# A change to a kernel

A Trainium2 kernel in Tile. Each change is traced through the code before it is run; then its result is given, and at the end why.

## The inputs

From the reference program:

~~~python
D_MODEL = 1024
BATCH = 1
SEQ = 1024
DEPTH = 1
CHUNK = 64
N_BRANCH = 4
D_MIX = 512
LRU_BLOCKS = 8
LRU_BLOCK = D_MIX // LRU_BLOCKS
LRU_CONV = 4
LRU_C = 8.0
SCONV_WIDTH = 3
RWKV_HEAD = 64
RWKV_HEADS = D_MIX // RWKV_HEAD
DECAY_LORA = 64
ICLR_LORA = 64
GATE_LORA = 128
GN_EPS = RWKV_HEAD * 1e-5
ATT_HEAD = 64
ATT_HEADS = D_MIX // ATT_HEAD
LEFT_CHUNKS = 8
BAND = (LEFT_CHUNKS + 1) * CHUNK
REL_CLIP = 128
NEG_INF = -1e30
D_FF = 4 * D_MODEL
D_PLE = 256
ALPHA = (2 * DEPTH) ** 0.25
BETA = (8 * DEPTH) ** -0.25
LN_EPS = 1e-5
COLS_A = 2 * D_MIX
COLS_B = 3 * D_MIX
COLS_C = 3 * D_MIX + DECAY_LORA + ICLR_LORA + GATE_LORA
COLS_D = 3 * D_MIX
IN_COLS = COLS_A + COLS_B + COLS_C + COLS_D
IN_SPLITS = (COLS_A, COLS_A + COLS_B, COLS_A + COLS_B + COLS_C)
RWKV_SPLITS = (D_MIX, 2 * D_MIX, 3 * D_MIX, 3 * D_MIX + DECAY_LORA, 3 * D_MIX + DECAY_LORA + ICLR_LORA)
kernel_name = 'hybrid_gated_streaming_encoder'
_first_inputs = setup_inputs
~~~

The reference program's inputs, by name, type and shape:

~~~text
x: float32 [1, 1024, 1024]
p: float32 [1, 1, 1024, 256]
w_in: float32 [1, 1024, 5888]
lru_conv_w: float32 [1, 4, 512]
lru_conv_b: float32 [1, 512]
lru_wr: float32 [1, 8, 64, 64]
lru_br: float32 [1, 512]
lru_wi: float32 [1, 8, 64, 64]
lru_bi: float32 [1, 512]
lru_lambda: float32 [1, 512]
sconv_w: float32 [1, 3, 512]
rwkv_mu: float32 [1, 1792]
rwkv_w0: float32 [1, 512]
rwkv_w2: float32 [1, 64, 512]
rwkv_a0: float32 [1, 512]
rwkv_a2: float32 [1, 64, 512]
rwkv_g2: float32 [1, 128, 512]
rwkv_k_k: float32 [1, 512]
rwkv_k_a: float32 [1, 512]
rwkv_r_k: float32 [1, 8, 64]
rwkv_gn_g: float32 [1, 512]
rwkv_gn_b: float32 [1, 512]
rel_bias: float32 [8, 257]
w_branch: float32 [1, 4, 512, 1024]
w_gate: float32 [1, 4, 1024, 1024]
b_gate: float32 [1, 4, 1024]
w_out: float32 [1, 1024, 1024]
ln1_g: float32 [1, 1024]
ln1_b: float32 [1, 1024]
w_ff1: float32 [1, 1024, 4096]
w_ff2: float32 [1, 4096, 1024]
w_ple: float32 [1, 256, 1024]
w_ple_gate: float32 [1, 1024, 1024]
b_ple_gate: float32 [1, 1024]
ln2_g: float32 [1, 1024]
ln2_b: float32 [1, 1024]
~~~

## The kernel

This version passes the check below. Parts that the changes do not touch are left out, as marked.

~~~python
import math
from contextlib import ExitStack
import numpy as np
import concourse.bass as bass
import concourse.tile as tile
from concourse import mybir
from concourse._compat import with_exitstack
F32 = mybir.dt.float32
F32R = mybir.dt.float32r
AF = mybir.ActivationFunctionType
ALU = mybir.AluOpType
AX = mybir.AxisListType
PSUM = bass.MemoryType.PSUM
DRAM = bass.MemoryType.DRAM
EH = 0.5 * math.exp(-0.5)
GN_EPS = 64e-5
LN_EPS = 1e-5
ALPHA = 2 ** 0.25
SQ2PI = math.sqrt(2.0 / math.pi)
def consts_np():
    P = 128
    i = np.arange(P)
    r, c = i[:, None], i[None, :]
    c64 = c[:, :64]
    strict, incl = (r % 64) < c64, (r % 64) <= c64
    lv = [(((r // (2 * z)) == (c // (2 * z))) & ((r // z) == (c // z) + 1))[:, (np.arange(P) // z) % 2 == 0] for z in (1, 2, 4, 8, 16, 32)]
    ones = (r // 64) == (c // 64)
    d1 = np.zeros((P, 260))
    d1[:, ::65] = 1
    return np.concatenate([np.eye(P), strict, incl] + lv + [ones, d1], 1).astype(np.float32)
C_A, C_Q, C_LV = 0, 64, 128
C_ON = C_LV + 384
C_D1 = C_ON + 128
C_N = C_D1 + 260
PB = {"g": 2, "r0": 1, "r1": 1, "q": 2, "o": 1, "s": 1}
class Rwkv:
    PTAG = {"pt": "r", "py": "r", "p12": "r", "po": "o", "px": "s", "pss": "s", "pp": "s", "py2": "s"}
    BUFS = {t: 2 for t in ("ar", "bk", "bkT", "AA", "Qs", "TTf", "W", "SV", "bv", "D", "zt", "gn", "wm")}
    BUFS["gg"] = 3
    ALT = ("YT", "Y", "Yo")
    def __init__(s, nc, pool, psum, ident, cst, pv, zs, ys):
        s.nc, s.pool, s.psum, s.ident, s.cst, s.pv, s.zs, s.ys = nc, pool, psum, ident, cst, pv, zs, ys
    def col(s, name, j):
        return s.pv[:, PVI[name], j:j + 1]
    def setup(s, cpool):
        nc, pv = s.nc, s.pv
        s.dec = cpool.tile([128, 4, 65], F32, name="dec")
        s.inv = cpool.tile([128, 4, 65], F32, name="inv")
        nc.gpsimd.memset(s.dec, 0.0)
        nc.gpsimd.memset(s.inv, 0.0)
        s.P = [cpool.tile([128, 2, 128], F32, name=f"P{i}") for i in range(3)]
        s.idr = cpool.tile([128, 128], F32R, name="idr")
        nc.scalar.activation(s.idr, s.ident, AF.Copy)
        s.nh = cpool.tile([128, 4], F32, name="nh4")
        nc.gpsimd.memset(s.nh, -0.5)
        s.cb = cpool.tile([128, 2], F32, name="cb")
        nc.vector.memset(s.cb[:, 0:1], -EH)
        nc.vector.memset(s.cb[:, 1:2], EH)
        s.ka = cpool.tile([128, 2, 4], F32, name="ka")
        nc.vector.tensor_scalar(s.ka[:, 0, :], pv[:, PVI['k_a'], :], 0.5, None, op0=ALU.mult)
        nc.vector.tensor_scalar(s.ka[:, 1, :], pv[:, PVI['k_a'], :], -0.5, 1.0, op0=ALU.mult, op1=ALU.add)
    def start_half(s, hf):
        for t in s.P:
            s.nc.gpsimd.memset(t, 0.0)
        s.ip = 0
    def unit(s, hf, b):
        nc, cst, ident = s.nc, s.cst, s.ident
        V, A, G, T, SY = nc.vector, nc.scalar, nc.gpsimd, nc.tensor, nc.sync
        u = f"_{hf}_{b}"
        j0 = 2 * hf
        def ps(n, w=512):
            tag = s.PTAG.get(n, "q")
            if tag == "r":
                tag += str(b % 2)
            return s.psum.tile([128, w], F32, tag=tag, name=n + u, bufs=PB[tag])
        def st(n, shape, tag=None, dt=F32):
            tag = tag or n
            if tag in s.ALT:
                tag += str(b % 2)
            return s.pool.tile(shape, dt, tag="rw_" + tag, name=n + u, bufs=s.BUFS.get(tag, 1))
        def fl(x):
            return x.rearrange("p a b -> p (a b)")
        def heads(x):
            return x.rearrange("p (h n) -> p h n", h=4)
# ... lines 85 to 98 left out
        D = st("D", [128, 4, 65])
        I = st("I", [128, 4, 65])
# ... lines 101 to 104 left out
        V.tensor_tensor_scan(fl(D), fl(dec), d1, 0.0, op0=ALU.mult, op1=ALU.add)
        V.tensor_tensor_scan(fl(I), fl(inv), d1, 0.0, op0=ALU.mult, op1=ALU.add)
        def ch(x):
            return x.rearrange("p a (c n) -> p a c n", c=2)
        def pc(x):
            return x.rearrange("p (a c) n -> p a c n", c=2)
        kk = st("kk", [128, 2, 128])
# ... lines 112 to 118 left out
        rows = (slice(64, 128), slice(0, 64))
# ... lines 120 to 129 left out
        V.tensor_tensor(km, km, k, op=ALU.mult)
        b2 = st("b2", [128, 2, 128], "tmp")
        V.scalar_tensor_tensor(b2, ta, 1.0, kk, op0=ALU.add, op1=ALU.mult)
# ... lines 133 to 147 left out
        AA = st("AA", [128, 4, 2, 64])
        Qs = st("Qs", [128, 4, 2, 64])
        mQ = cst[:, None, None, C_Q:C_Q + 64].to_broadcast((128, 2, 2, 64))
        q2 = [ps("pq"), ps("pq")]
# ... lines 152 to 169 left out
        SV = st("SV", [128, 2, 256])
# ... lines 171 to 179 left out
        W = st("W", [128, 256])
        A.activation(W, pw, AF.Copy)
        YT = st("YT", [128, 4, 128], dt=F32R)
        V.tensor_tensor(YT, Af, cst[:, None, C_ON:C_ON + 128].to_broadcast((128, 4, 128)), op=ALU.mult)
        Y = st("Y", [128, 4, 128], dt=F32R)
        def transposed(dst, src, n):
            p = ps("pt")
            for h in range(4):
                T.transpose(p[:, h * 128:h * 128 + 128], src.bitcast(F32)[:, h, :], ident)
            A.activation(dst, heads(p), AF.Copy)
        transposed(Y, YT, 0)
        for li in range(6):
# ... lines 192 to 199 left out
            p1 = ps("py", 256)
# ... lines 201 to 203 left out
            YT = st("YT", [128, 4, 128], dt=F32R)
            transposed(YT, Y, 1 + li)
        Tn, TN = Y, YT
        pr = ps("py")
# ... lines 208 to 210 left out
        R = st("R", [128, 4, 128], dt=F32R)
        V.tensor_tensor(R, heads(pr), Tn.bitcast(F32), op=ALU.subtract)
# ... lines 213 to 216 left out
        V.tensor_tensor(TTf, heads(pcr), TN.bitcast(F32), op=ALU.add)
        X = st("X", [128, 256])
        po = ps("po", 256)
        for c in range(2):
# ... lines 221 to 223 left out
            PD = st("PD", [128, 2, 128])
# ... lines 225 to 234 left out
            pp = ps("pp", 256)
# ... lines 236 to 263 left out
        G.tensor_tensor(y, y, bv, op=ALU.add)
        G.tensor_tensor(y, y, gg, op=ALU.mult)
        SY.dma_start(s.ys[j0:j0 + 2, :, tok].rearrange("t p n -> p t n"), y)
        return mark.ins
PV = ['w0', 'a0', 'k_k', 'k_a', 'r_k', 'gn_g', 'gn_b', 'cw0', 'cw1', 'cw2', 'cw3', 'cb', 'br', 'bi', 'lam', 'sw0', 'sw1', 'sw2']
PVI = {n: i for i, n in enumerate(PV)}
W_A, W_B, W_C, W_D = 0, 8, 20, 34
HP = 3000
LAG = 2
NO = 5
NZ = 10
NB = 3
SK = 0
LO = 2
L0 = 3
N0 = 4
NOB = 6
DP = 2
PF = 4
NG = 14
NH = 8
NA = 1.6
class Gemm:
    def __init__(s, nc, wpool, psum):
        s.nc = nc
        s.wpool = wpool
        s.psum = psum
    def split(s, src, hi, lo):
        s.nc.scalar.activation(hi, src, AF.Copy)
        s.nc.vector.tensor_tensor(lo, src, hi.bitcast(F32), op=ALU.subtract)
    def load(s, dram, n, name, whole=False):
        r = []
        wf = s.wpool.tile([128, n], F32, tag="wf", name="wf" + name, padded_shape=[128, 1024], bufs=2)
        s.nc.sync.dma_start(wf, dram)
        for c in range(0, n, 512):
            wh = s.wpool.tile([128, 512], F32R, tag="wh", name=f"wh{name}{c}")
            wl = s.wpool.tile([128, 512], F32R, tag="wl", name=f"wl{name}{c}")
            s.split(wf[:, c:c + 512], wh, wl)
            r += [(wh[:, k:k + 128], wl[:, k:k + 128]) for k in range(0, 512, 128)] if not whole else [(wh, wl)]
        return r
    def acc(s, ps, terms, first=True, last=True):
        n = len(terms)
        mm = s.nc.tensor.matmul
        for i, (lh, ll, rh, rl) in enumerate(terms):
            mm(ps, lh, rh, start=first and i == 0, stop=False)
            mm(ps, lh, rl, start=False, stop=False)
            mm(ps, ll, rh, start=False, stop=last and i == n - 1)
@with_exitstack
def trunk(ctx, tc, xT, xn, pT, w_in, w_gate, w_branch, w_out, w_ff1, w_ff2, w_ple, w_pg,
          pvd, mud, bgd, lrud, lora, biasd, b256, rows, cstd, mskd, out):
    nc = tc.nc
    V, A, G, T, SY = nc.vector, nc.scalar, nc.gpsimd, nc.tensor, nc.sync
    cp = ctx.enter_context(tc.tile_pool(name="cp", bufs=1))
    dr = ctx.enter_context(tc.tile_pool(name="dr", bufs=1, space=DRAM))
    wp = ctx.enter_context(tc.tile_pool(name="wp", bufs=3))
    psum = ctx.enter_context(tc.tile_pool(name="psum", bufs=2, space=PSUM))
    bp = ctx.enter_context(tc.tile_pool(name="bp", bufs=1))
    tp = ctx.enter_context(tc.tile_pool(name="tp", bufs=4))
    gm = Gemm(nc, wp, psum)
    def tmp(name):
        return tp.tile([128, 512], F32, tag="tmp", name=name)
    def ps(tag, name, w=512):
        return psum.tile([128, w], F32, tag=tag, name=name, bufs=PB[tag])
    zs = dr.tile([2, 12, 128, 1024], F32, name="zs")
    zw = dr.tile([128, 1024], F32, name="zw")
    qkv = dr.tile([3, 4, 128, 1024], F32, name="qkv")
    gsd = dr.tile([32, 128, 1024], F32, name="gsd")
    ysd = [dr.tile([4, 128, 1024], F32, name=f"ys{n}") for n in range(4)]
    xs = []
    def gemm_x(w, name, tag="g"):
        w = gm.load(w, 1024, name)
        for h in range(2):
            p = ps(tag, f"g{name}{h}")
            sl = slice(h * 512, h * 512 + 512)
            gm.acc(p, [w[k] + (xs[k][0][:, sl], xs[k][1][:, sl]) for k in range(8)])
            yield h, sl, p
    def gate(g):
        for h, sl, p in gemm_x(w_gate[g // 8, g % 8], f"gt{g}"):
            t = tmp(f"tg{g}{h}")
            A.activation(t, p, AF.Tanh, scale=0.5, bias=hbg[:, g:g + 1])
            yield h, sl, t
    def spill(g):
        for h, sl, t in gate(g):
            SY.dma_start(gsd[g, :, sl], t)
            yield 1
    spilled = [g for g in range(16) if g % 8 >= 1 + g // 8 * SK][:NG]
    with tc.tile_pool(name="mx", bufs=1) as mx:
        def t4(name, w=1024):
            return mx.tile([128, w], F32, tag="t4", name=name, bufs=6, padded_shape=[128, 1028])
        wz = mx.tile([128, 512], mybir.dt.bfloat16, tag="rw_X", name="wz")
        V.memset(wz, 0.0)
        pz = ps("s", "pz")
        for _ in range(NZ):
            T.matmul(pz, wz[:, 0:128], wz, start=True, stop=True)
        wt = [wp.tile([128, 1024], F32, tag="wf", name=f"wfc{i}", bufs=2) for i in (12, 13)]
        wf0 = [[], []]
        def first(i, c):
            wf, kw = wt[i][:, c:c + 512], [dict(name=f"w{t}c{12 + i}{c}") for t in "hl"]
            SY.dma_start(wf, w_in[W_C + 12 + i][:, c:c + 512])
            if i and c:
                wh, wl = (mx.tile([128, 512], F32R, tag=f"rw_{t}0", **k) for t, k in zip(("YT", "Y"), kw))
            else:
                wh, wl = (wp.tile([128, 512], F32R, tag=t, **k) for t, k in zip(("wh", "wl"), kw))
            gm.split(wf, wh, wl)
            wf0[i] += [(wh[:, k:k + 128], wl[:, k:k + 128]) for k in range(0, 512, 128)]
        zp = [[ps(t, f"gc{12 + i}{h}") for h in range(2)] for i, t in enumerate("gq")]
        first(0, 0)
        for k in range(8):
            xf = t4(f"xf{k}")
            SY.dma_start(xf, xT[k])
            xh = bp.tile([128, 1024], F32R, tag=f"s1_{k}", name=f"xh{k}")
            xl = bp.tile([128, 1024], F32R, tag=f"s2_{k}", name=f"xl{k}")
# ... lines 376 to 383 left out
        ident = cp.tile([128, 128], F32, name="ident")
        SY.dma_start(ident, cstd[:, 0:128])
        hbg = cp.tile([128, 32], F32, name="hbg")
        SY.dma_start(hbg, bgd)
        V.tensor_scalar(hbg, hbg, 0.5, None, op0=ALU.mult)
        nh = cp.tile([128, 4], F32, name="nh")
        G.memset(nh, -0.5)
        cst = mx.tile([128, C_N], F32, name="cst")
        SY.dma_start(cst, cstd[:, 128:])
        pv = mx.tile([128, len(PV), 4], F32, name="pv")
        SY.dma_start(pv, pvd)
        mu = mx.tile([128, 2, 14], F32, name="mu")
        SY.dma_start(mu[:, 0, :], mud)
        V.tensor_scalar(mu[:, 1, :], mu[:, 0, :], -1.0, 1.0, op0=ALU.mult, op1=ALU.add)
        hb = mx.tile([128, 2, 4], F32, name="hb")
        V.tensor_scalar(hb, pv[:, 0:2, :], 0.5, None, op0=ALU.mult)
        R = Rwkv(nc, mx, psum, ident, cst, pv, zs, ysd[2])
        R.setup(mx)
        H = (slice(0, 512), slice(512, 1024))
        def shifted(x, n, sl):
            return x[:, sl.start + n:sl.stop + n]
# ... lines 405 to 422 left out
        def low_rank(d):
            def rw(tag, name, dt=F32R):
                return mx.tile([128, 512], dt, tag="rw_" + tag, name=name, bufs=R.BUFS[tag])
# ... lines 426 to 457 left out
        def qkv_tile(i, j):
            for h, sl, p in gemm_x(w_in[W_D + 4 * i + j], f"d{i}{j}"):
                t = tmp(f"dh{i}{j}{h}")
                A.activation(t, p, AF.Copy, scale=0.125 if i == 0 else 1.0)
                SY.dma_start(qkv[i, j, :, sl], t)
        def pvc(n, j):
            return pv[:, PVI[n], j:j + 1]
        lv = mx.tile([128, 12, 4], F32, name="lv")
# ... lines 466 to 483 left out
        def lru(j):
            wri = mx.tile([128, 2, 128], F32, tag="wri", name=f"wri{j}")
# ... lines 486 to 550 left out
        def chain(*gs):
            for g in gs:
                yield from g
        def zc(tiles):
            for i in tiles:
                zc_tile(i)
                yield 2
        def halves(hf):
            return [q + 2 * hf + p for q in (0, 4, 8) for p in range(2)]
# ... lines 560 to 565 left out
        def qkvs():
            for j in range(4):
                for i in range(3):
                    qkv_tile(i, j)
                    yield 2
        oth = chain(zc(halves(1)), qkvs(), *(g for j in range(4) for g in (lru(j), sconv(j))), *(spill(g) for g in spilled[:NG - NB]))
        left = [0.0]
        def run(it, n):
            left[0] += n
            while left[0] > 0:
                w = next(it, None)
                if w is None:
                    return
                left[0] -= w
        marks = []
        for hf in range(2):
            R.start_half(hf)
            for b in range(8):
                with tc.high_priority(HP):
                    marks.append(R.unit(hf, b))
                with ExitStack() as after:
                    if len(marks) > max(LAG, L0):
                        after.enter_context(tc.issue_after(marks[-1 - LAG]))
                    run(oth, NO if len(marks) > N0 else NOB)
        run(oth, 1000)
    with tc.tile_pool(name="lt", bufs=1) as lt, ExitStack() as es:
        def slot(kind, i, shape, dt, name):
            return pools[kind].tile(shape, dt, tag=f"{kind}_{i}", name=name)
        pools = {"s3": lt, "s4": lt}
        ap = es.enter_context(tc.tile_pool(name="ap", bufs=1))
        msk = ap.tile([128, 640], F32, name="msk")
        SY.dma_start(msk, mskd)
        b2 = ap.tile([128, 8], F32, name="b2")
        SY.dma_start(b2, b256.partition_broadcast(128))
        def half(name):
            return ap.tile([128, 512], F32, tag="qk", name=name, bufs=1)
        def head(hd):
            q2, kh, kl = (ap.tile([128, 1024], F32R, tag=t, name=f"{t}{hd}", bufs=2) for t in ("q2", "kh", "kl"))
            r = hd % 2 * 64
            for g in range(2):
                sl = slice(g * 512, g * 512 + 512)
                for i in range(2):
                    t = half(f"qk{i}{hd}{g}")
# ... lines 609 to 615 left out
            bt = ap.tile([128, 256], F32, tag="bt", name=f"bt{hd}", bufs=2)
# ... lines 617 to 619 left out
        def attention(j):
# ... lines 621 to 630 left out
            ot = slot("s3", 1, [128, 1024], F32, f"ot{j}")
            def products(p, i, lo, n):
                for kx in (kh, kl):
                    T.matmul(p[:, 0:n], q2[:, i * 128:i * 128 + 128], kx[:, lo:lo + n], start=kx is kh, stop=kx is kl)
            def scores(i, par):
# ... lines 636 to 639 left out
                S = ap.tile([128, 640], F32, tag="aS", name="S" + u, bufs=1 + DP)
                sm = ap.tile([128, 6], F32, tag="sm", name="sm" + u, bufs=4)
                p2 = ps(f"r{i % 2}", "p2" + u)
# ... lines 643 to 656 left out
            def values(i, par, S, sm, n, k0):
                u = f"{j}_{i}_{par}"
                PT = ap.tile([128, 640], F32, tag="PT", name="PT" + u, bufs=2)
# ... lines 660 to 684 left out
            def retire():
                args = pend.pop(0)
                values(*args)
                if args[1] == 1 and args[0] % 4 == 3:
                    finish(args[0] // 4)
# ... lines 690 to 701 left out
        def attentions():
            heads.append(head(0))
            for j in range(4):
                yield from attention(j)
        att = attentions()
        owed = [0.0]
        def attend(n):
            owed[0] += n * NA
            n = int(owed[0])
            owed[0] -= n
            with tc.high_priority(HP):
                for _ in range(n):
                    next(att, None)
        acc = {}
        mH, mL = {}, {}
        late = list(range(24, 24 + NH))
        def gated(n, j):
            if n * 8 + j in spilled + late:
                ts = [tmp(f"tl{n}{j}{h}") for h in range(2)]
                for h, t in enumerate(ts):
                    SY.dma_start(t, gsd[n * 8 + j, :, h * 512:h * 512 + 512])
                attend(1)
                return ts
            ts = [t for _, _, t in gate(n * 8 + j)]
            attend(3)
            return ts
        attend(0)
        for g in spilled[NG - NB:]:
            attend(2)
            for _ in spill(g):
                pass
        for n in range(4):
            if n == 3:
                for g in late:
                    attend(2)
                    for _ in spill(g):
                        pass
                attend(1000)
                es.close()
                pools["s5"] = es.enter_context(tc.tile_pool(name="l2", bufs=1))
            ysp = []
            gts = {0: gated(n, 0)}
            for k in range(4):
                if n == 3 and k == 3:
                    ysp.append(ylast)
                    continue
                yf = wp.tile([128, 1024], F32, tag="wf", name=f"yf{n}{k}", bufs=2)
                SY.dma_start(yf, ysd[n][k])
                yh = slot("s4", 2 * k, [128, 1024], F32R, f"yh{n}{k}")
                yl = slot("s4", 2 * k + 1, [128, 1024], F32R, f"yl{n}{k}")
                gm.split(yf, yh, yl)
                ysp.append((yh, yl))
            for j in range(8):
                if j < 7:
                    gts[j + 1] = gated(n, j + 1)
                gt = gts.pop(j)
                wb = gm.load(w_branch[n, j], 512, f"wb{n}{j}")
                jp, jo = j // 2, j % 2
                for h in range(2):
# ... lines 761 to 769 left out
                    if n < 3:
                        G.tensor_tensor(acc[jp, h][:, jo, :], acc[jp, h][:, jo, :], gt[h], op=ALU.add)
                        continue
                    V.tensor_tensor(gt[h], acc[jp, h][:, jo, :], gt[h], op=ALU.add)
                    if jo == 0:
                        mH[jp, h] = slot("s5", 2 * jp + h, [128, 2, 512], F32R, f"mH{jp}{h}")
                        mL[jp, h] = slot("s3", 2 * jp + h, [128, 2, 512], F32R, f"mL{jp}{h}")
                    gm.split(gt[h], mH[jp, h][:, jo, :], mL[jp, h][:, jo, :])
        def slab(w, k, name):
            wf = wp.tile([128, 1024], F32, tag="wf", name=f"{name}f{k}", bufs=2)
            SY.dma_start(wf, w)
            wh = bp.tile([128, 1024], F32R, tag=f"s1_{k}", name=f"{name}h{k}")
            wl = bp.tile([128, 1024], F32R, tag=f"s2_{k}", name=f"{name}l{k}")
            gm.split(wf, wh, wl)
            return wh, wl
        def row(i, s, name):
            t = slot("s3", 8 + s, [128, 1024], F32, name)
            SY.dma_start(t, rows[i:i + 1, :].partition_broadcast(128))
            return t
        PT3 = ["g", "r0", "o", "q", "g", "r1", "s", "q"]
        def norm(v, name, g, b, o, dst=None):
            st = pools["s5"].tile([128, 2, 6], F32, tag="st", name="st" + name, bufs=2)
            mv = pools["s5"].tile([128, 5], F32, tag="mv", name="mv" + name, bufs=2)
            for h in range(2):
                V.bn_stats(st[:, h, :], v[h])
            V.bn_aggr(mv[:, 0:2], st)
            V.tensor_scalar(mv[:, 2:3], mv[:, 1:2], LN_EPS, None, op0=ALU.add)
            G.tensor_tensor(mv[:, 3:4], mv[:, 2:3], nh[:, 0:1], op=ALU.pow)
            for h in range(2):
                V.scalar_tensor_tensor(v[h], v[h], mv[:, 0:1], g[:, h * 512:h * 512 + 512], op0=ALU.subtract, op1=ALU.mult)
            for h in range(2):
                sl = slice(h * 512, h * 512 + 512)
                V.scalar_tensor_tensor(o[:, sl], v[h], mv[:, 3:4], b[:, sl], op0=ALU.mult, op1=ALU.add)
                if dst is not None:
                    SY.dma_start(dst[:, sl], o[:, sl])
        wo = [slab(w_out[k], k, "wo") for k in range(8)]
        g1, b1 = row(0, 0, "g1"), row(1, 1, "b1")
        x1 = []
        xH, xL = {}, {}
        def x1_transposed(i):
            hh, cs = i // 4, slice((i % 4) * 128, (i % 4) * 128 + 128)
            for kq in range(2):
                p = ps("gq"[kq], f"tx{i}{kq}")
                for c in range(4):
                    k = kq * 4 + c
                    T.transpose(p[:, c * 128:c * 128 + 128], x1[i][:, k * 128:k * 128 + 128], ident)
                for kp in (2 * kq, 2 * kq + 1):
                    if i % 4 == 0:
                        xH[kp, hh] = slot("s5", 2 * kp + hh, [128, 2, 512], F32R, f"x1H{kp}{hh}")
                        xL[kp, hh] = slot("s3", 2 * kp + hh, [128, 2, 512], F32R, f"x1L{kp}{hh}")
                    pp = p[:, (kp % 2) * 256:(kp % 2) * 256 + 256].rearrange("p (a b) -> p a b", a=2)
                    A.activation(xH[kp, hh][:, :, cs], pp, AF.Copy)
                    V.tensor_tensor(xL[kp, hh][:, :, cs], pp, xH[kp, hh][:, :, cs].bitcast(F32), op=ALU.subtract)
        for i in range(8):
            hh, cs = i // 4, slice((i % 4) * 128, (i % 4) * 128 + 128)
            xr = []
            for h in range(2):
                p = ps(PT3[(2 * i + h) % 8], f"wo{i}{h}")
                sl = slice(h * 512, h * 512 + 512)
                t = tmp(f"xr{i}{h}")
                SY.dma_start(t, xn[i * 128:i * 128 + 128, sl])
                A.activation(t, t, AF.Copy, scale=ALPHA)
                gm.acc(p, [(mH[k // 2, hh][:, k % 2, cs], mL[k // 2, hh][:, k % 2, cs], wo[k][0][:, sl], wo[k][1][:, sl]) for k in range(8)])
                V.scalar_tensor_tensor(t, p, 0.5, t, op0=ALU.mult, op1=ALU.add)
                xr.append(t)
            x1t = slot("s4", i, [128, 1024], F32, f"x1_{i}")
            norm(xr, f"n1{i}", g1, b1, x1t)
            x1.append(x1t)
            for t in {4: (0,), 5: (1, 2), 6: (3,)}.get(i, ()):
                x1_transposed(t)
        for i in range(4, 8):
            x1_transposed(i)
        bpl = row(4, 0, "bpl")
        pi = [0]
        def pst(name):
            pi[0] += 1
            return ps(PT3[pi[0] % 8], name)
        def embedding(n, h):
            r = n % 2 * 4
            sl = slice(h * 512, h * 512 + 512)
            wpg = []
            for k in range(0, 8, 2):
                wf = wp.tile([128, 2, 512], F32, tag="wf", name=f"pgf{k}{h}", bufs=2)
                SY.dma_start(wf, w_pg[k:k + 2, :, sl].rearrange("k p n -> p k n"))
                for i in range(2):
                    kk = k + i
                    w = bp.tile([128, 2, 512], F32R, tag=f"s{1 + kk // 4}_{r + kk % 4}", name=f"pg{kk}{h}")
                    gm.split(wf[:, i, :], w[:, 0, :], w[:, 1, :])
                    wpg.append((w[:, 0, :], w[:, 1, :]))
            wf = wp.tile([128, 2, 512], F32, tag="wf", name=f"plf{h}", bufs=2)
            SY.dma_start(wf, w_ple[:, :, sl].rearrange("k p n -> p k n"))
            wpl = []
            for k in range(2):
                w = bp.tile([128, 2, 512], F32R, tag=f"s2_{(r + 4) % 8 + 2 + k}", name=f"plw{k}{h}")
                gm.split(wf[:, k, :], w[:, 0, :], w[:, 1, :])
                wpl.append((w[:, 0, :], w[:, 1, :]))
            for i in range(8):
                hh, cs = i // 4, slice((i % 4) * 128, (i % 4) * 128 + 128)
                pf = pools["s5"].tile([128, 2, 128], F32, tag="pf", name=f"pf{i}{h}", bufs=2)
                SY.dma_start(pf, pT[:, :, i * 128:i * 128 + 128].rearrange("k p n -> p k n"))
                ph = pools["s5"].tile([128, 2, 128], F32R, tag="ph", name=f"ph{i}{h}", bufs=2)
                pl = pools["s5"].tile([128, 2, 128], F32R, tag="pl", name=f"pl{i}{h}", bufs=2)
                gm.split(pf, ph, pl)
                p = pst(f"pg{i}{h}")
                gm.acc(p, [(xH[k // 2, hh][:, k % 2, cs], xL[k // 2, hh][:, k % 2, cs]) + wpg[k] for k in range(8)])
                t = tmp(f"pt{i}{h}")
                V.tensor_tensor(t, p, bpl[:, sl], op=ALU.add)
                A.activation(t, t, AF.Tanh, scale=0.5)
                V.tensor_scalar(t, t, 0.5, 0.5, op0=ALU.mult, op1=ALU.add)
                p2 = pst(f"pl{i}{h}")
                gm.acc(p2, [(ph[:, k, :], pl[:, k, :]) + wpl[k] for k in range(2)])
                V.tensor_tensor(t, t, p2, op=ALU.mult)
                G.tensor_tensor(x1[i][:, sl], x1[i][:, sl], t, op=ALU.add)
        def feed_forward(n, fs, first=False, last=False):
            act, w2 = [], []
            for q, f in enumerate(fs):
                r = (2 * n + q) % 4
                ah = bp.tile([128, 1024], F32R, tag=f"s1_{2 * r}", name=f"ah{f}")
                al = bp.tile([128, 1024], F32R, tag=f"s1_{2 * r + 1}", name=f"al{f}")
                w1 = gm.load(w_ff1[f], 1024, f"f1{f}")
                for h in range(2):
                    sl = slice(h * 512, h * 512 + 512)
                    p = pst(f"f1{f}{h}")
                    gm.acc(p, [w1[k] + (xH[k // 2, h][:, k % 2, :], xL[k // 2, h][:, k % 2, :]) for k in range(8)])
                    t = tmp(f"rl{f}{h}")
                    A.activation(t, p, AF.Relu)
                    G.tensor_tensor(t, t, t, op=ALU.mult)
                    gm.split(t, ah[:, sl], al[:, sl])
                act.append((ah, al))
            for q, f in enumerate(fs):
                r = (2 * n + q) % 4
                wf = wp.tile([128, 1024], F32, tag="wf", name=f"w2f{f}", bufs=2)
                SY.dma_start(wf, w_ff2[f])
                wh = bp.tile([128, 1024], F32R, tag=f"s2_{2 * r}", name=f"w2h{f}")
                wl = bp.tile([128, 1024], F32R, tag=f"s2_{2 * r + 1}", name=f"w2l{f}")
                gm.split(wf, wh, wl)
                w2.append((wh, wl))
            for i in range(8):
                ts_ = slice(i * 128, i * 128 + 128)
                for h in range(2):
                    sl = slice(h * 512, h * 512 + 512)
                    p = pst(f"f2{n}{i}{h}")
                    gm.acc(p, [(act[q][0][:, ts_], act[q][1][:, ts_], w2[q][0][:, sl], w2[q][1][:, sl]) for q in range(len(fs))])
                    if first:
                        V.scalar_tensor_tensor(x1[i][:, sl], x1[i][:, sl], ALPHA, p, op0=ALU.mult, op1=ALU.add)
                    else:
                        V.tensor_tensor(x1[i][:, sl], x1[i][:, sl], p, op=ALU.add)
                if last:
                    norm([x1[i][:, 0:512], x1[i][:, 512:1024]], f"n2{i}", g2, b2_, x1[i], out[i * 128:i * 128 + 128, :])
        feed_forward(0, [0, 1], first=True)
        embedding(1, 0)
        feed_forward(2, [2, 3])
        embedding(3, 1)
        g2, b2_ = row(2, 0, "g2"), row(3, 1, "b2r")
        for g in range(2, 14):
            feed_forward(g + 2, [2 * g, 2 * g + 1])
        feed_forward(16, [28, 29, 30, 31], last=True)
def _pack(i):
    f = lambda a: np.ascontiguousarray(a, dtype=a.dtype)
    g = {n: np.asarray(a) for n, a in i.items()}
    P = 128
    d = {}
    x = g['x'][0]
    d['xT'] = f(x.T).reshape(8, P, 1024)
    d['xn'] = f(x)
    d['pT'] = f(g['p'][0, 0].T).reshape(2, P, 1024)
    def cols(w, kt):
        n = w.shape[1] // P
        return f(w.reshape(kt, P, n, P).transpose(2, 1, 0, 3)).reshape(n, P, kt * P)
    d['w_in'] = cols(g['w_in'][0], 8)
    d['w_gate'] = np.stack([cols(g['w_gate'][0, n], 8) for n in range(4)])
    d['w_branch'] = np.stack([cols(g['w_branch'][0, n], 4) for n in range(4)])
    d['w_out'] = f(g['w_out'][0]).reshape(8, P, 1024)
    d['w_ff1'] = cols(g['w_ff1'][0], 8)
    d['w_ff2'] = f(g['w_ff2'][0]).reshape(32, P, 1024)
    d['w_ple'] = f(g['w_ple'][0]).reshape(2, P, 1024)
    d['w_pg'] = f(g['w_ple_gate'][0]).reshape(8, P, 1024)
    vec = lambda a: np.asarray(a).reshape(4, P).T
    cw, sw = g['lru_conv_w'][0], g['sconv_w'][0]
    vs = [g['rwkv_w0'][0], g['rwkv_a0'][0], g['rwkv_k_k'][0], g['rwkv_k_a'][0], g['rwkv_r_k'][0], g['rwkv_gn_g'][0], g['rwkv_gn_b'][0],
          cw[0], cw[1], cw[2], cw[3], g['lru_conv_b'][0], g['lru_br'][0], g['lru_bi'][0], g['lru_lambda'][0], sw[0], sw[1], sw[2]]
    d['pvd'] = f(np.stack([vec(v) for v in vs], 1))
    d['mud'] = f(g['rwkv_mu'][0].reshape(14, P).T)
    d['bgd'] = f(g['b_gate'][0].reshape(32, P).T)
    l = np.zeros((2, 4, P, P), np.float32)
    for t, w in enumerate((g['lru_wr'][0], g['lru_wi'][0])):
        for b in range(8):
            o = (b % 2) * 64
            l[t, b // 2, o:o + 64, o:o + 64] = w[b]
    d['lrud'] = l
    lo = np.zeros((3, P, 512), np.float32)
    lo[0] = np.concatenate([g['rwkv_w2'][0]] * 2)
    lo[1] = np.concatenate([g['rwkv_a2'][0]] * 2)
    lo[2] = g['rwkv_g2'][0]
    d['lora'] = lo
    q = np.arange(P)[:, None]
    s = np.arange(256)[None, :]
    d['biasd'] = f(g['rel_bias'][:, np.clip(P + q - s, -128, 128) + 128])
    d['b256'] = f(g['rel_bias'][:, 256])
    d['rows'] = np.stack([g['ln1_g'][0], g['ln1_b'][0], g['ln2_g'][0], g['ln2_b'][0], g['b_ple_gate'][0]])
    d['cstd'] = consts_np()
    m = np.zeros((P, 640), np.float32)
    m[64:, 0:64] = -1e30
    m[0:64, 384 + 192:640] = -1e30
    d['mskd'] = m
    return d
_ORDER = ['xT', 'xn', 'pT', 'w_in', 'w_gate', 'w_branch', 'w_out', 'w_ff1', 'w_ff2', 'w_ple', 'w_pg',
          'pvd', 'mud', 'bgd', 'lrud', 'lora', 'biasd', 'b256', 'rows', 'cstd', 'mskd']
def build(nc, arrays):
    args = [nc.dram_tensor(n, arrays[n].shape, mybir.dt.from_np(arrays[n].dtype), kind="ExternalInput").ap() for n in _ORDER]
    args.append(nc.dram_tensor("out", (1024, 1024), F32, kind="ExternalOutput").ap())
    with tile.TileContext(nc, schedule_with_timeline_sim=True) as tc:
        trunk(tc, *args)
def kernel(**inputs):
    import concourse.bacc as _bacc
    from concourse.bass_utils import run_bass_kernel_spmd as _run
    nc = _bacc.Bacc("TRN2", target_bir_lowering=False, num_devices=1)
    arrays = _pack(inputs)
    build(nc, arrays)
    r = _run(nc, [arrays], core_ids=[0])
    return r.results[0]["out"].reshape(1, 1024, 1024)
~~~

## The check

Each version is built for the chip and then run in the instruction-level simulator with its race detector on. The run must end, and the outputs must be finite and agree with the reference within bounds. A version can fail by a data race, a semaphore race, a deadlock, NaN or inf, wrong values, a read of memory that it has not written, or a refusal by the build. The simulator fills memory that was never written with NaN and refuses most reads of bytes that still belong to an earlier tile. Tile gives a tile its slot at its first write; tiles of one tag take their slots in the order in which the code first writes them, while other ready work may be reordered; a deadlock over slots is found when the kernel is built.

## Change 1, to the kernel above

~~~diff
--- before.py
+++ after.py
@@ -301,16 +301,16 @@
             s.split(wf[:, c:c + 512], wh, wl)
             r += [(wh[:, k:k + 128], wl[:, k:k + 128]) for k in range(0, 512, 128)] if not whole else [(wh, wl)]
         return r
-    def acc(s, ps, terms, first=True, last=True):
+    def acc(s, ps, terms, first=True, last=True, **kw):
         n = len(terms)
         mm = s.nc.tensor.matmul
         for i, (lh, ll, rh, rl) in enumerate(terms):
-            mm(ps, lh, rh, start=first and i == 0, stop=False)
-            mm(ps, lh, rl, start=False, stop=False)
-            mm(ps, ll, rh, start=False, stop=last and i == n - 1)
+            mm(ps, lh, rh, start=first and i == 0, stop=False, **kw)
+            mm(ps, lh, rl, start=False, stop=False, **kw)
+            mm(ps, ll, rh, start=False, stop=last and i == n - 1, **kw)
 @with_exitstack
 def trunk(ctx, tc, xT, xn, pT, w_in, w_gate, w_branch, w_out, w_ff1, w_ff2, w_ple, w_pg,
-          pvd, mud, bgd, lrud, lora, biasd, b256, rows, cstd, mskd, out):
+          pvd, mud, bgd, bpd, lrud, lora, biasd, b256, rows, cstd, mskd, out):
     nc = tc.nc
     V, A, G, T, SY = nc.vector, nc.scalar, nc.gpsimd, nc.tensor, nc.sync
     cp = ctx.enter_context(tc.tile_pool(name="cp", bufs=1))
@@ -328,6 +328,7 @@
     zw = dr.tile([128, 1024], F32, name="zw")
     qkv = dr.tile([3, 4, 128, 1024], F32, name="qkv")
     gsd = dr.tile([32, 128, 1024], F32, name="gsd")
+    actd = dr.tile([32, 128, 1024], F32, name="actd")
     ysd = [dr.tile([4, 128, 1024], F32, name=f"ys{n}") for n in range(4)]
     xs = []
     def gemm_x(w, name, tag="g"):
@@ -591,7 +592,7 @@
     with tc.tile_pool(name="lt", bufs=1) as lt, ExitStack() as es:
         def slot(kind, i, shape, dt, name):
             return pools[kind].tile(shape, dt, tag=f"{kind}_{i}", name=name)
-        pools = {"s3": lt, "s4": lt}
+        pools = {"s1": bp, "s2": bp, "s3": lt, "s4": lt}
         ap = es.enter_context(tc.tile_pool(name="ap", bufs=1))
         msk = ap.tile([128, 640], F32, name="msk")
         SY.dma_start(msk, mskd)
@@ -738,7 +739,7 @@
                         pass
                 attend(1000)
                 es.close()
-                pools["s5"] = es.enter_context(tc.tile_pool(name="l2", bufs=1))
+                pools["s5"] = pools["s6"] = es.enter_context(tc.tile_pool(name="l2", bufs=1))
             ysp = []
             gts = {0: gated(n, 0)}
             for k in range(4):
@@ -787,6 +788,10 @@
             SY.dma_start(t, rows[i:i + 1, :].partition_broadcast(128))
             return t
         PT3 = ["g", "r0", "o", "q", "g", "r1", "s", "q"]
+        pi = [0]
+        def pst(name):
+            pi[0] += 1
+            return ps(PT3[pi[0] % 8], name)
         def norm(v, name, g, b, o, dst=None):
             st = pools["s5"].tile([128, 2, 6], F32, tag="st", name="st" + name, bufs=2)
             mv = pools["s5"].tile([128, 5], F32, tag="mv", name="mv" + name, bufs=2)
@@ -804,8 +809,13 @@
                     SY.dma_start(dst[:, sl], o[:, sl])
         wo = [slab(w_out[k], k, "wo") for k in range(8)]
         g1, b1 = row(0, 0, "g1"), row(1, 1, "b1")
+        hbp = pools["s5"].tile([128, 8], F32, tag="hbp", name="hbp")
+        SY.dma_start(hbp, bpd)
+        V.tensor_scalar(hbp, hbp, 0.5, None, op0=ALU.mult)
         x1 = []
-        xH, xL = {}, {}
+        raw = {}
+        def rawslot(kp, hh):
+            return ("s6", kp) if hh == 0 else ("s5", 2 * kp)
         def x1_transposed(i):
             hh, cs = i // 4, slice((i % 4) * 128, (i % 4) * 128 + 128)
             for kq in range(2):
@@ -815,11 +825,16 @@
                     T.transpose(p[:, c * 128:c * 128 + 128], x1[i][:, k * 128:k * 128 + 128], ident)
                 for kp in (2 * kq, 2 * kq + 1):
                     if i % 4 == 0:
-                        xH[kp, hh] = slot("s5", 2 * kp + hh, [128, 2, 512], F32R, f"x1H{kp}{hh}")
-                        xL[kp, hh] = slot("s3", 2 * kp + hh, [128, 2, 512], F32R, f"x1L{kp}{hh}")
+                        raw[kp, hh] = slot(*rawslot(kp, hh), [128, 2, 512], F32, f"x1R{kp}{hh}")
                     pp = p[:, (kp % 2) * 256:(kp % 2) * 256 + 256].rearrange("p (a b) -> p a b", a=2)
-                    A.activation(xH[kp, hh][:, :, cs], pp, AF.Copy)
-                    V.tensor_tensor(xL[kp, hh][:, :, cs], pp, xH[kp, hh][:, :, cs].bitcast(F32), op=ALU.subtract)
+                    (A.activation if kp % 2 else V.tensor_scalar)(raw[kp, hh][:, :, cs], pp, *((AF.Copy,) if kp % 2 else (1.0, None, ALU.mult)))
+        XB = {}
+        def block(name, kt, src, tag):
+            hi = slot(*tag[0], [128, 2, 512], F32R, f"x{name}h{kt}")
+            lo = slot(*tag[1], [128, 2, 512], F32R, f"x{name}l{kt}")
+            for c in range(2):
+                gm.split(src[:, c, :], hi[:, c, :], lo[:, c, :])
+                XB[name, kt + c] = (hi[:, c, :], lo[:, c, :])
         for i in range(8):
             hh, cs = i // 4, slice((i % 4) * 128, (i % 4) * 128 + 128)
             xr = []
@@ -837,93 +852,171 @@
             x1.append(x1t)
             for t in {4: (0,), 5: (1, 2), 6: (3,)}.get(i, ()):
                 x1_transposed(t)
+            if i == 6:
+                for kp in range(2):
+                    block("11", 2 * kp, raw[kp, 0], (("s3", 4 * kp), ("s3", 4 * kp + 2)))
         for i in range(4, 8):
             x1_transposed(i)
-        bpl = row(4, 0, "bpl")
-        pi = [0]
-        def pst(name):
-            pi[0] += 1
-            return ps(PT3[pi[0] % 8], name)
-        def embedding(n, h):
-            r = n % 2 * 4
-            sl = slice(h * 512, h * 512 + 512)
-            wpg = []
-            for k in range(0, 8, 2):
-                wf = wp.tile([128, 2, 512], F32, tag="wf", name=f"pgf{k}{h}", bufs=2)
-                SY.dma_start(wf, w_pg[k:k + 2, :, sl].rearrange("k p n -> p k n"))
-                for i in range(2):
-                    kk = k + i
-                    w = bp.tile([128, 2, 512], F32R, tag=f"s{1 + kk // 4}_{r + kk % 4}", name=f"pg{kk}{h}")
-                    gm.split(wf[:, i, :], w[:, 0, :], w[:, 1, :])
-                    wpg.append((w[:, 0, :], w[:, 1, :]))
-            wf = wp.tile([128, 2, 512], F32, tag="wf", name=f"plf{h}", bufs=2)
-            SY.dma_start(wf, w_ple[:, :, sl].rearrange("k p n -> p k n"))
-            wpl = []
-            for k in range(2):
-                w = bp.tile([128, 2, 512], F32R, tag=f"s2_{(r + 4) % 8 + 2 + k}", name=f"plw{k}{h}")
-                gm.split(wf[:, k, :], w[:, 0, :], w[:, 1, :])
-                wpl.append((w[:, 0, :], w[:, 1, :]))
-            for i in range(8):
-                hh, cs = i // 4, slice((i % 4) * 128, (i % 4) * 128 + 128)
-                pf = pools["s5"].tile([128, 2, 128], F32, tag="pf", name=f"pf{i}{h}", bufs=2)
-                SY.dma_start(pf, pT[:, :, i * 128:i * 128 + 128].rearrange("k p n -> p k n"))
-                ph = pools["s5"].tile([128, 2, 128], F32R, tag="ph", name=f"ph{i}{h}", bufs=2)
-                pl = pools["s5"].tile([128, 2, 128], F32R, tag="pl", name=f"pl{i}{h}", bufs=2)
-                gm.split(pf, ph, pl)
-                p = pst(f"pg{i}{h}")
-                gm.acc(p, [(xH[k // 2, hh][:, k % 2, cs], xL[k // 2, hh][:, k % 2, cs]) + wpg[k] for k in range(8)])
-                t = tmp(f"pt{i}{h}")
-                V.tensor_tensor(t, p, bpl[:, sl], op=ALU.add)
-                A.activation(t, t, AF.Tanh, scale=0.5)
+        def places():
+            for k in range(8):
+                yield "s1", k
+                yield "s2", k
+            for k in range(4):
+                yield "s3", 2 * k + 1
+                yield "s5", 2 * k + 1
+        pl = places()
+        def two():
+            return next(pl), next(pl)
+        def combine():
+            for kp in range(2):
+                block("21", 2 * kp, raw[2 + kp, 0], two())
+            for kp in range(2):
+                for c in range(2):
+                    V.tensor_tensor(raw[kp, 0][:, c, :], raw[kp, 1][:, c, :], raw[kp, 0][:, c, :], op=ALU.subtract)
+            t2 = []
+            for kp in range(2):
+                t2.append(slot("s3", 8 + kp, [128, 2, 512], F32, f"xT2{kp}"))
+                for c in range(2):
+                    V.tensor_tensor(t2[kp][:, c, :], raw[2 + kp, 1][:, c, :], raw[kp, 0][:, c, :], op=ALU.subtract)
+                block("T2", 2 * kp, t2[kp], two())
+            for kp in range(2):
+                block("T1", 2 * kp, raw[kp, 0], two())
+            for kp in range(2):
+                for c in range(2):
+                    G.tensor_tensor(raw[kp, 1][:, c, :], raw[2 + kp, 1][:, c, :], raw[kp, 1][:, c, :], op=ALU.subtract)
+                block("T3", 2 * kp, raw[kp, 1], two())
+            for kp in range(2):
+                block("22", 2 * kp, raw[2 + kp, 1], two())
+            for kp in range(2):
+                for c in range(2):
+                    G.tensor_tensor(raw[2 + kp, 0][:, c, :], raw[2 + kp, 0][:, c, :], t2[kp][:, c, :], op=ALU.subtract)
+                block("T4", 2 * kp, raw[2 + kp, 0], two())
+        late_tags = [("s5", 0), ("s5", 2), ("s5", 4), ("s5", 6), ("s3", 8), ("s3", 9)]
+        nt, ns = [0], [0]
+        def htmp(name):
+            nt[0] += 1
+            n = nt[0] % 10
+            if n < 4:
+                return tmp(name)
+            return slot(*late_tags[n - 4], [128, 512], F32, name)
+        def seven(w0, w1, name, sink, tiles=htmp):
+            wf = []
+            for i, w in enumerate((w0, w1)):
+                t = wp.tile([128, 1024], F32, tag="wf", name=f"wf{name}{i}", bufs=2)
+                SY.dma_start(t, w)
+                wf.append(t)
+            a11, a12, a21, a22 = (t[:, h * 512:h * 512 + 512] for t in wf for h in range(2))
+            def product(src, n, p, x, first=True):
+                wh = wp.tile([128, 512], F32R, tag="wh", name=f"wh{name}{n}")
+                wl = wp.tile([128, 512], F32R, tag="wl", name=f"wl{name}{n}")
+                gm.split(src, wh, wl)
+                gm.acc(p, [(wh[:, k * 128:k * 128 + 128], wl[:, k * 128:k * 128 + 128]) + XB[x, k] for k in range(4)], first, skip_group_check=not first)
+            def total(n, u, v, op):
+                t = wp.tile([128, 512], F32, tag=f"S{n}", name=f"S{n}{name}", bufs=1)
+                G.tensor_tensor(t, u, v, op=op)
+                return t
+            ns[0] += 1
+            a = ps("g", f"a{name}")
+            product(a11, 1, a, "11")
+            p1 = tiles(f"p1{name}")
+            A.activation(p1, a, AF.Copy)
+            c = ps(f"r{ns[0] % 2}", f"c{name}")
+            product(a12, 2, c, "21")
+            V.tensor_tensor(p1, c, p1, op=ALU.add)
+            sink(0, 0, p1, None)
+            yield
+            s1 = total(1, a21, a22, ALU.add)
+            s2 = total(2, s1, a11, ALU.subtract)
+            product(s2, 3, a, "T2", first=False)
+            u2 = tiles(f"u2{name}")
+            A.activation(u2, a, AF.Copy)
+            b = ps("q", f"b{name}")
+            product(s1, 4, b, "T1")
+            p5 = tiles(f"p5{name}")
+            A.activation(p5, b, AF.Copy)
+            s3, s4 = a21, a12
+            G.tensor_tensor(s3, a11, a21, op=ALU.subtract)
+            G.tensor_tensor(s4, a12, s2, op=ALU.subtract)
+            product(s3, 5, a, "T3", first=False)
+            V.tensor_tensor(p5, a, p5, op=ALU.add)
+            sink(1, 1, p5, None)
+            product(s4, 6, b, "22", False)
+            V.tensor_tensor(u2, b, u2, op=ALU.add)
+            sink(0, 1, u2, None)
+            product(a22, 7, a, "T4", False)
+            sink(1, 0, None, a)
+        def embedding(n):
+            def sink(i, j, t, p):
+                ct = 2 * n + i
+                sl = slice(j * 512, j * 512 + 512)
+                if t is None:
+                    t = tmp(f"pt{ct}{j}")
+                A.activation(t, t if p is None else p, AF.Tanh, scale=0.5, bias=hbp[:, ct:ct + 1])
                 V.tensor_scalar(t, t, 0.5, 0.5, op0=ALU.mult, op1=ALU.add)
-                p2 = pst(f"pl{i}{h}")
-                gm.acc(p2, [(ph[:, k, :], pl[:, k, :]) + wpl[k] for k in range(2)])
+                p2 = ps("o", f"pl{ct}{j}")
+                gm.acc(p2, [(plw[:, 0, k, i * 128:i * 128 + 128], plw[:, 1, k, i * 128:i * 128 + 128], pTh[k][:, sl], pTl[k][:, sl]) for k in range(2)])
                 V.tensor_tensor(t, t, p2, op=ALU.mult)
-                G.tensor_tensor(x1[i][:, sl], x1[i][:, sl], t, op=ALU.add)
-        def feed_forward(n, fs, first=False, last=False):
+                p3 = ps("s", f"pq{ct}{j}")
+                for q in range(4):
+                    T.transpose(p3[:, q * 128:q * 128 + 128], t[:, q * 128:q * 128 + 128], ident)
+                for q in range(4):
+                    xs_ = x1[4 * j + q][:, ct * 128:ct * 128 + 128]
+                    V.scalar_tensor_tensor(xs_, xs_, ALPHA, p3[:, q * 128:q * 128 + 128], op0=ALU.mult, op1=ALU.add)
+            wf = tmp(f"plf{n}").rearrange("p (k n) -> p k n", k=2)
+            SY.dma_start(wf, w_ple[:, :, n * 256:n * 256 + 256].rearrange("k p n -> p k n"))
+            plw = pools["s5"].tile([128, 2, 2, 256], F32R, tag="plw", name=f"plw{n}")
+            gm.split(wf, plw[:, 0], plw[:, 1])
+            yield from seven(w_pg[2 * n], w_pg[2 * n + 1], f"pg{n}", sink, tmp)
+        def run_all(it):
+            for _ in it:
+                pass
+        def feed1(n):
+            def sink(i, j, t, p):
+                if t is None:
+                    t = htmp(f"rl{n}{i}{j}")
+                A.activation(t, t if p is None else p, AF.Relu)
+                G.tensor_tensor(t, t, t, op=ALU.mult)
+                SY.dma_start(actd[2 * n + i, :, j * 512:j * 512 + 512], t)
+            yield from seven(w_ff1[2 * n], w_ff1[2 * n + 1], f"f1{n}", sink)
+        combine()
+        pTh, pTl = [], []
+        for k in range(2):
+            pf = slot("s6", 2 * k, [128, 1024], F32, f"pf{k}")
+            SY.dma_start(pf, pT[k])
+            pTh.append(slot("s6", 2 * k + 1, [128, 1024], F32R, f"ph{k}"))
+            pTl.append(slot("s5", 4 * k, [128, 1024], F32R, f"pl{k}"))
+            gm.split(pf, pTh[k], pTl[k])
+        es_ = [embedding(n) for n in range(4)]
+        fs_ = [feed1(n) for n in range(16)]
+        for f in es_ + fs_:
+            run_all(f)
+        free = [("s1", k) for k in range(8)] + [("s2", k) for k in range(8)] + [("s3", k) for k in range(8)] + [("s5", 2 * k + 1) for k in range(4)] + [("s6", k) for k in range(4)]
+        fi = [0]
+        def place(name):
+            fi[0] += 1
+            return slot(*free[fi[0] % len(free)], [128, 1024], F32R, name)
+        def feed2(n, fs, last=False):
             act, w2 = [], []
-            for q, f in enumerate(fs):
-                r = (2 * n + q) % 4
-                ah = bp.tile([128, 1024], F32R, tag=f"s1_{2 * r}", name=f"ah{f}")
-                al = bp.tile([128, 1024], F32R, tag=f"s1_{2 * r + 1}", name=f"al{f}")
-                w1 = gm.load(w_ff1[f], 1024, f"f1{f}")
-                for h in range(2):
-                    sl = slice(h * 512, h * 512 + 512)
-                    p = pst(f"f1{f}{h}")
-                    gm.acc(p, [w1[k] + (xH[k // 2, h][:, k % 2, :], xL[k // 2, h][:, k % 2, :]) for k in range(8)])
-                    t = tmp(f"rl{f}{h}")
-                    A.activation(t, p, AF.Relu)
-                    G.tensor_tensor(t, t, t, op=ALU.mult)
-                    gm.split(t, ah[:, sl], al[:, sl])
-                act.append((ah, al))
-            for q, f in enumerate(fs):
-                r = (2 * n + q) % 4
-                wf = wp.tile([128, 1024], F32, tag="wf", name=f"w2f{f}", bufs=2)
-                SY.dma_start(wf, w_ff2[f])
-                wh = bp.tile([128, 1024], F32R, tag=f"s2_{2 * r}", name=f"w2h{f}")
-                wl = bp.tile([128, 1024], F32R, tag=f"s2_{2 * r + 1}", name=f"w2l{f}")
-                gm.split(wf, wh, wl)
-                w2.append((wh, wl))
+            for f in fs:
+                for src, dst, nm in ((actd[f], act, "a"), (w_ff2[f], w2, "w")):
+                    wf = wp.tile([128, 1024], F32, tag="wf", name=f"{nm}2f{f}", bufs=2)
+                    SY.dma_start(wf, src)
+                    hi, lo = place(f"{nm}2h{f}"), place(f"{nm}2l{f}")
+                    gm.split(wf, hi, lo)
+                    dst.append((hi, lo))
             for i in range(8):
                 ts_ = slice(i * 128, i * 128 + 128)
                 for h in range(2):
                     sl = slice(h * 512, h * 512 + 512)
                     p = pst(f"f2{n}{i}{h}")
                     gm.acc(p, [(act[q][0][:, ts_], act[q][1][:, ts_], w2[q][0][:, sl], w2[q][1][:, sl]) for q in range(len(fs))])
-                    if first:
-                        V.scalar_tensor_tensor(x1[i][:, sl], x1[i][:, sl], ALPHA, p, op0=ALU.mult, op1=ALU.add)
-                    else:
-                        V.tensor_tensor(x1[i][:, sl], x1[i][:, sl], p, op=ALU.add)
+                    V.tensor_tensor(x1[i][:, sl], x1[i][:, sl], p, op=ALU.add)
                 if last:
                     norm([x1[i][:, 0:512], x1[i][:, 512:1024]], f"n2{i}", g2, b2_, x1[i], out[i * 128:i * 128 + 128, :])
-        feed_forward(0, [0, 1], first=True)
-        embedding(1, 0)
-        feed_forward(2, [2, 3])
-        embedding(3, 1)
         g2, b2_ = row(2, 0, "g2"), row(3, 1, "b2r")
-        for g in range(2, 14):
-            feed_forward(g + 2, [2 * g, 2 * g + 1])
-        feed_forward(16, [28, 29, 30, 31], last=True)
+        groups = [[f, f + 1] for f in range(0, 28, 2)] + [[28, 29, 30, 31]]
+        for n, fs in enumerate(groups):
+            feed2(n, fs, last=n == len(groups) - 1)
 def _pack(i):
     f = lambda a: np.ascontiguousarray(a, dtype=a.dtype)
     g = {n: np.asarray(a) for n, a in i.items()}
@@ -943,7 +1036,7 @@
     d['w_ff1'] = cols(g['w_ff1'][0], 8)
     d['w_ff2'] = f(g['w_ff2'][0]).reshape(32, P, 1024)
     d['w_ple'] = f(g['w_ple'][0]).reshape(2, P, 1024)
-    d['w_pg'] = f(g['w_ple_gate'][0]).reshape(8, P, 1024)
+    d['w_pg'] = cols(g['w_ple_gate'][0], 8)
     vec = lambda a: np.asarray(a).reshape(4, P).T
     cw, sw = g['lru_conv_w'][0], g['sconv_w'][0]
     vs = [g['rwkv_w0'][0], g['rwkv_a0'][0], g['rwkv_k_k'][0], g['rwkv_k_a'][0], g['rwkv_r_k'][0], g['rwkv_gn_g'][0], g['rwkv_gn_b'][0],
@@ -951,6 +1044,7 @@
     d['pvd'] = f(np.stack([vec(v) for v in vs], 1))
     d['mud'] = f(g['rwkv_mu'][0].reshape(14, P).T)
     d['bgd'] = f(g['b_gate'][0].reshape(32, P).T)
+    d['bpd'] = f(g['b_ple_gate'][0].reshape(8, P).T)
     l = np.zeros((2, 4, P, P), np.float32)
     for t, w in enumerate((g['lru_wr'][0], g['lru_wi'][0])):
         for b in range(8):
@@ -966,7 +1060,7 @@
     s = np.arange(256)[None, :]
     d['biasd'] = f(g['rel_bias'][:, np.clip(P + q - s, -128, 128) + 128])
     d['b256'] = f(g['rel_bias'][:, 256])
-    d['rows'] = np.stack([g['ln1_g'][0], g['ln1_b'][0], g['ln2_g'][0], g['ln2_b'][0], g['b_ple_gate'][0]])
+    d['rows'] = np.stack([g['ln1_g'][0], g['ln1_b'][0], g['ln2_g'][0], g['ln2_b'][0]])
     d['cstd'] = consts_np()
     m = np.zeros((P, 640), np.float32)
     m[64:, 0:64] = -1e30
@@ -974,7 +1068,7 @@
     d['mskd'] = m
     return d
 _ORDER = ['xT', 'xn', 'pT', 'w_in', 'w_gate', 'w_branch', 'w_out', 'w_ff1', 'w_ff2', 'w_ple', 'w_pg',
-          'pvd', 'mud', 'bgd', 'lrud', 'lora', 'biasd', 'b256', 'rows', 'cstd', 'mskd']
+          'pvd', 'mud', 'bgd', 'bpd', 'lrud', 'lora', 'biasd', 'b256', 'rows', 'cstd', 'mskd']
 def build(nc, arrays):
     args = [nc.dram_tensor(n, arrays[n].shape, mybir.dt.from_np(arrays[n].dtype), kind="ExternalInput").ap() for n in _ORDER]
     args.append(nc.dram_tensor("out", (1024, 1024), F32, kind="ExternalOutput").ap())
@@ -983,7 +1077,7 @@
 def kernel(**inputs):
     import concourse.bacc as _bacc
     from concourse.bass_utils import run_bass_kernel_spmd as _run
-    nc = _bacc.Bacc("TRN2", target_bir_lowering=False, num_devices=1)
+    nc = _bacc.Bacc("TRN2", target_bir_lowering=False, num_devices=1, dynamic_dma_scratch_size=1024)
     arrays = _pack(inputs)
     build(nc, arrays)
     r = _run(nc, [arrays], core_ids=[0])
~~~

### Trace

1. The hunks, in order.
- `acc` takes `**kw` for its three matmuls. `trunk` gains the argument `bpd`. A DRAM tile `actd` [32,128,1024] is added.
- `pools` gains "s1" and "s2" (both `bp`), and "s6" shares pool `l2` with "s5". `pst` moves up. `hbp` is added.
- `xH`/`xL` become `raw`, plain F32, in s6_kp (token half 0) and s5_2kp (half 1). `block` splits into `XB`.
- `places`, `combine`, `htmp`, `seven`, a new `embedding`, `feed1` and `feed2` replace the old embedding and feed-forward.
- `_pack` lays `w_pg` out by columns, adds `bpd` and drops row 4. The DMA scratch is set to 1024.

2. Is the seven-product algebra right? Take A as weights (row = output tile, column = k half) and B as x1 transposed (row = k half, column = token half).
- `a11, a12, a21, a22` come from w0[0:512], w0[512:], w1[0:512], w1[512:]. `cols` puts k tiles 0..3 in the first 512 columns.
- `raw` pair kp holds k tiles 2kp and 2kp+1, because `pp` takes `(kp % 2) * 256` of group kq. So kp 0,1 are k half 0, matching `XB[name, kt + c]` for k 0..3.
- `combine`: raw[kp,0] becomes B12−B11 = T1; t2 = B22−T1; raw[kp,1] = B22−B12 = T3; raw[2+kp,0] = B21−T2, a negated T4.
- "11" is split at i == 6, before T1 overwrites it; tiles 0..3 are transposed by then (4:(0), 5:(1,2), 6:(3)). "21" is split at the top of `combine`.

3. The sums by bank.
- Bank a holds A11·B11. Adding c = A12·B21 to its copy gives C11, `sink(0, 0)`.
- s2·T2 is added to a, giving U2, copied to u2. s3·T3 is added, then p5 = a + s1·T1 = C22, `sink(1, 1)`.
- Bank b becomes s1·T1 + s4·B22; with u2 it is C12, `sink(0, 1)`.
- Last, a += a22·(B21−T2) gives C21, `sink(1, 0)`.
All four agree with the seven-product scheme.

4. Does accumulation resume legally after a read? On first=False, `start=first and i == 0` is False. The Trainium skill's PSUM page says a matmul without the first flag adds where the written bit is set, that the last flag has no effect, and that a synchronised partial read is allowed. The bits were set by product 1 over all 128×512, and no other tile shares that bank: PB sums to 2+1+1+2+1+1 = 8. The engine reads of a and the next matmuls are ordered by Tile's same-bank tracking. `skip_group_check` is passed as False on starting products and True on resuming ones. Product order on PE matches the required sums.

5. In-place weights: `s3, s4 = a21, a12`. a21 is read by `total(1, ...)` first, and a12 by product 2 first. s2 is computed before s4. a22 is never overwritten before product 7. Tile orders these write-after-read pairs.

6. Slots around the transposes.
- raw[kp,0] goes to fresh s6_0..3. raw[kp,1] goes to s5_0,2,4,6, which held mH[kp,0]; those are read only for i 0..3, and the first write is `x1_transposed(4)` after the loop.
- Block "11" takes s3_0,2,4,6, holding mL[.,0], also last read at i = 3.
- `two()` is called 12 times, for 24 places. `places` yields 16 + 8 = 24, so no StopIteration. s1/s2 held `wo`, and odd s3/s5 held mL/mH of half 1, all last read at i = 7.
- t2 takes s3_8, s3_9, after the last `norm` with g1, b1.

7. Slots after `combine`.
- pf/ph take s6_0..3 and pTl takes s5_0, s5_4: raw[0,0], raw[1,0], raw[2,0], raw[3,0], raw[0,1], raw[2,1], all consumed by earlier blocks.
- `late_tags` include s5_0 and s5_4, still holding pTl. Could a live pTl be displaced? `embedding` passes `tmp` as `tiles`; only `feed1` calls `htmp`, and every embedding is traced first. The slot waits for readers that do not depend on it.
- s3_8 and s3_9 are shared later with g2, b2_, after feed1's temporaries.

8. Temporaries: each embedding takes five of `tmp` (plf, p1, u2, p5, pt) with four slots. The fifth reuses plf, whose split comes earlier; the next plf follows p1, finished in `sink(0, 0)`. In feed1, `htmp` indexes `n - 4` = 0..5 over six tags. Two live `wf` tiles match bufs=2, and the next pair waits on product 7 of the previous call. S1/S2 have one slot each, read within their call. No cycle appears.

9. Embedding: `hbp` is 0.5·b by feature, on partitions, with column ct = 2n+i. Weight columns `n * 256` plus `i * 128` are the same ct. t is [feature, token]; four transposes give tokens 4j+q. Each (x1 tile, ct) pair is met once, so ALPHA multiplies once, and feed2 then only adds. The old first-group ALPHA is thereby replaced exactly.

10. Feed-forward: feed1 writes actd[2n+i] at both halves for n 0..15, so all 32 rows are written before feed2 reads `actd[f]`; it is a pool tile, so Tile tracks the DRAM dependency as for `gsd`. `place` has 16+8+4+4 = 32 slots; an ordinary group takes 8 and the last 16, so none repeats within a group. g2 and b2_ are assigned before the first call.

11. Operands: Vector reads at most one PSUM input (`c, p1`, `a, p5`, `b, u2`, `t, p2`, `xs_, p3`). GpSimd touches only SBUF, including t in feed1. Matmul operands are F32R on both sides; `transpose` has F32 t and ident. `tensor_scalar(..., 1.0, None, ALU.mult)` gives op0 by position.

12. Space, in bytes per partition, in the final phase.
- cp 512+128+32 = 672; wp 8192+6144+6144+4096 = 24576; bp 65536; tp 8192; lt 40960+32768 = 73728. Together 172704.
- l2: s5 32768, s6 16384, st 128, mv 64, hbp 32, plw 4096 = 53472. Total 226176.
- The SBUF page gives 224 KiB = 229376 active; less the scratch of 1024 that is about 228,200. The remainder is about 2,000.
The printed DMAs go through `SY`, so the small scratch has no GpSimd user in sight. Left-out lines could hold further tiles (an acc placement, parts of cp), which cannot be added here. The earlier phases grow by only the 4096 of S1/S2, against 15360 gained if the former reserve was the 16 KiB the page names.

13. The host side: `_ORDER` and the `trunk` parameters both put bpd after bgd. Rows 0..3 are the only ones read now.

14. Weighing: no printed line yields a fault. The riskiest access is the resumed accumulation into bank a after its reads, closed by `start=first and i == 0` together with the bits set in product 1, `skip_group_check` True on the resuming products and Tile's same-bank tracking. What remains is the thin space margin (a build refusal) and added rounding from the differences, small with hi/lo splits. The forecast is that it passes.

Verdict before the run: it passes the check (chance of passing: 80 in 100).

### Result

The version passed the check. It also gave the right result on a Trainium2 chip.

## Why change 1 passed

A near version deadlocked:

~~~text
DeadlockException: Deadlock detected!
Tile wfpg10_14557 (needed by I-14558, InstDMACopy from kernel.py::906) is waiting for a slot of tag 'wf' of pool 'wp' (bufs=2); all of that tag's slots are held by wfpg00_14492, wfpg01_14494.
Tile plw1_14554 (needed by I-14555, InstActivation from kernel.py::292) is waiting for a slot of tag 'plw' of pool 'l2' (bufs=1); all of that tag's slots are held by plw0_14489.
If the tiles on a line above must be live at the same time, raise bufs= for their tag or give some of them another tag.
  line 1087, in kernel: build(nc, arrays)
  line 1080, in build: with tile.TileContext(nc, schedule_with_timeline_sim=True) as tc:
~~~

From that version to this one (the hunks that bear on the fault; 6 others are left out):

~~~diff
--- before.py
+++ after.py
@@ -988,11 +989,5 @@
         es_ = [embedding(n) for n in range(4)]
         fs_ = [feed1(n) for n in range(16)]
-        next(es_[0])
-        next(es_[1])
-        run_all(es_[0])
-        run_all(es_[1])
-        run_all(es_[2])
-        run_all(es_[3])
-        for f in fs_:
+        for f in es_ + fs_:
             run_all(f)
         free = [("s1", k) for k in range(8)] + [("s2", k) for k in range(8)] + [("s3", k) for k in range(8)] + [("s5", 2 * k + 1) for k in range(4)] + [("s6", k) for k in range(4)]
~~~

The easiest place to break is the pair of `wf` slots that one `seven` call holds across its bare `yield`. Before that `yield` only `a11` and `a12` have fed products; afterwards `total(1, a21, a22, ALU.add)`, `total(2, s1, a11, ALU.subtract)`, `s4` over `a12` and product 7 still read them. Both tiles therefore stay live, and the tag has `bufs=2`. `plw` has one slot and is read in all four sinks, three of them after the `yield`.

The line that keeps this right is `for f in es_ + fs_:` with `run_all(f)`: each generator is exhausted before the next one asks for a tile.

The near version ran `next(es_[0])`, `next(es_[1])` first. The second traced the writes of `plw1` and `wfpg10` before the readers that release `plw0`, `wfpg00` and `wfpg01`. The message names exactly this: I-14558 waits for `wf` held by `wfpg00_14492` and `wfpg01_14494`, and I-14555 waits for `plw` held by `plw0_14489`.

The deciding rule is that a tag's tiles get slots in the order in which the code first writes them, a settled fact that the message bears out; the counts come from the code. The altered PSUM tags and `skip_group_check` do not appear in the message.

The trace in hindsight. The forecast was right. Steps 7 and 8 come nearest: "every embedding is traced first" and the match of two `wf` tiles to `bufs=2`. Neither names the `yield`, the `run_all` loop or the single `plw` slot, and step 14 ranked bank a as riskiest.

Step 8 is false in "the next pair waits on product 7". The first of the pair needs only the slot of `wf{name}0`, whose last reader is the split of `s4` in product 6; only the second waits for product 7's split of `a22`.

The other numbers recount: 24 places, 32 feed2 slots, 8 banks, 226176 bytes, about 2,000 spare. Step 12 said that left-out tiles could not be added; the passing build settles that doubt, and the passing run the rounding doubt of step 14.

To carry over. When a Tile change drives generators that hold tiles across a `yield`, list the tiles still to be read at that point and check that every tag has slots for all generators open at once, in the order in which the driver resumes them.
